# A change to a kernel

A Trainium2 kernel in Tile. Each change is traced through the code before it is run; then its result is given, and at the end why.

## The inputs

From the reference program:

~~~python
D_MODEL = 1024
BATCH = 1
SEQ = 256
DEPTH = 2
HEAD_DIM = 64
ROPE_THETA = 10000.0
NORM_EPS = 1e-6
D_FF = 4 * D_MODEL
Q_BLOCK = 128
A_HEADS = D_MODEL // (2 * HEAD_DIM)
IDX_HEADS = 4
DSA_TOPK = 256
B_HEADS = D_MODEL // (2 * HEAD_DIM)
B_KV_GROUPS = 2
CMP_BLOCK = 32
CMP_STRIDE = 16
CMP_HIDDEN = 256
SLC_BLOCK = 64
SLC_TOPN = 16
WINDOW = 512
C_HEADS = D_MODEL // (2 * HEAD_DIM)
EVEN_SPLITS = (A_HEADS * HEAD_DIM, HEAD_DIM, HEAD_DIM, IDX_HEADS * HEAD_DIM, HEAD_DIM, IDX_HEADS, B_HEADS * HEAD_DIM, 6 * B_KV_GROUPS * HEAD_DIM, 3 * B_HEADS)
EVEN_IN = sum(EVEN_SPLITS)
EVEN_MIX = (A_HEADS + B_HEADS) * HEAD_DIM
ODD_MIX = C_HEADS * 2 * HEAD_DIM
ODD_IN = 3 * ODD_MIX
N_MIXERS = 2
N_POOL_LAYERS = (DEPTH + 1) // 2
N_MOBA_LAYERS = DEPTH // 2
POOL_WINDOWS = (2, 4, 8, 16)
N_POOL_GROUPS = len(POOL_WINDOWS)
POOL_GROUP = D_MODEL // N_POOL_GROUPS
N_HEADS = D_MODEL // HEAD_DIM
MOBA_BLOCK = 256
MOBA_TOPK = 3
Q_CHUNK = 128
NUM_BUCKETS = 32
EPS = 1e-6
def setup_inputs(seed=0):
    out = dict(first_inputs(seed))
    for name, value in second_inputs(seed + 1).items():
        if name != "x":
            out[name + "_2"] = value
    return out
def setup_inputs(seed=0):
    import zlib
    import numpy as np
    out = dict(_drawn_inputs(seed))
    spreads = {}
    factors = {'even_cmp_pe': 8.0,
     'odd_lambda': 8.0,
     'norm_mix_2': 8.0,
     'norm_mlp_2': 4.654,
     'pool_scale_2': 4.25,
     'norm_final_2': 7.892,
     'rel_bias_2': 4.937}
    for name, (base, spread) in spreads.items():
        noise = np.random.default_rng([zlib.crc32(name.encode()), seed]).standard_normal(out[name].shape)
        drawn = base * np.exp(spread * noise) if base else spread * noise
        out[name] = jnp.asarray(drawn.astype(out[name].dtype))
    for name, factor in factors.items():
        out[name] = (out[name] * factor).astype(out[name].dtype)
    return out
~~~

## The kernel

This version passes the check below. Parts that the changes do not touch are left out, as marked.

~~~python
import math
from collections import deque
from contextlib import ExitStack
import concourse.bass as bass
import concourse.tile as tile
from concourse import mybir
from concourse._compat import with_exitstack
F32 = mybir.dt.float32
F32R = mybir.dt.float32r
BF16 = mybir.dt.bfloat16
I32 = mybir.dt.int32
AF = mybir.ActivationFunctionType
ALU = mybir.AluOpType
AX = mybir.AxisListType
D = 1024
T = 256
NK = 8
EPS = 1e-6
NEG = -1e30
LAMBDA_INIT = 0.8 - 0.6 * math.exp(-0.3)
C0_W = 476
K_ID, K_C, K_S, K_CM, K_M2, K_BM, K_SUM = 0, 128, 256, 384, 414, 798, 806
K_END = 838
V_MIX0, V_MIX1, V_MLP0, V_MLP1, V_FIN, V_MIX0B, V_MIX1B, V_MLP0B, V_MLP1B, V_PS, V_FINB = range(11)
PIECE, PIECE_ATT, RAW_RING, WP_RING = 1024, 512, 4, 3
AHEAD = 2
SUMS_AT, ROWS_AT, HID_AT, HOOK_AT = 9, 3, 10, 8
# ... lines 28 to 30 left out
TURN = ((1.46, 6.0), (0.0, 6.25), (0.0, 3.2))
OFF_RING = (("w1", 0, 0), ("w1", 0, 1), ("w1", 1, 0))
VEC_EVAC = ((), (0,), (0,))
ORDER0 = (("c", 0), ("c", 1), ("c", 3), ("c", 2), ("w1", 0), ("w1", 1), ("c", 4))
FILL0 = (0.0, 0.33, 5.4, 0.0)
CMP_WAIT = 1.02
QA_P = "am"
QB_P = "tm"
QI_P = "aa"
CMP_P = "tmpmam"
SCC_P = "am"
CPS_P = "ap"
ADD_QI = "GV"
ADD_QB = "GV"
ADD_QA = "GV"
ADD_D = "GG"
NSA_V = (6, 7, 9, 10, 11)
DSA_G = (2, 3, 4, 6, 7)
F_TOPK = 4.04
F_L0 = (3, (17, 0.3, 0.05), (22, 0.0, 0.74), (99, 0.0, 1.3))
F_DIFF = (2, (5, 1.4, 2.5), (15, 0.3, 0.6), (99, 0.6, 0.6))
TURN1 = (8.5, 1.64)
SUBLN_LAG = 2
F_MOBA = (2, (8, 0.48, 2.56), (16, 0.6, 0.6), (99, 0.6, 0.6))
class Background:
    def __init__(self):
        self.q = []
    def add(self, gen, front=False):
        e = [gen, 0.0]
        self.q.insert(0 if front else len(self.q), e)
        return e
    def elapse(self, us):
        for e in self.q:
            e[1] -= us
    def step(self):
# ... lines 66 to 80 left out
        return v
    def fill(self, us):
        while us > 0 and any(e[1] <= 0 for e in self.q):
            us -= self.step()
    def finish(self, e=None):
        while self.q if e is None else any(o is e for o in self.q):
            self.step()
@with_exitstack
def two_blocks_kernel(ctx: ExitStack, tc: tile.TileContext, A, out):
    nc = tc.nc
    ctx.enter_context(tc.manual_schedule())
    pool = lambda name, bufs, **k: ctx.enter_context(tc.tile_pool(name=name, bufs=bufs, **k))
    const = pool("const", 1)
    big = pool("big", 1)
    rawp = pool("rawp", RAW_RING)
# ... lines 96 to 99 left out
    PS = bass.MemoryType.PSUM
    acc_p = pool("acc_p", 4, space=PS)
    mm_p = pool("mm_p", 2, space=PS)
# ... lines 103 to 105 left out
    PP = dict(t=tp_p, p=pv_p, m=mm_p, a=acc_p)
    V, S, G, PE = nc.vector, nc.scalar, nc.gpsimd, nc.tensor
    bg = Background()
    fill = bg.fill
    def act(o, i, func=AF.Copy, **k):
        S.activation(o, i, func, **k)
    def tt(o, a, b, op, eng=None):
        (eng or V).tensor_tensor(o, a, b, op=op)
    def stt(o, a, s, b, op0, op1, **k):
        V.scalar_tensor_tensor(o, a, s, b, op0=op0, op1=op1, **k)
    def ts(o, a, s0, s1, op0, op1=None):
        if op1 is None:
            V.tensor_scalar(o, a, s0, None, op0=op0)
        else:
            V.tensor_scalar(o, a, s0, s1, op0=op0, op1=op1)
    def w2k(dt=F32, n=512, name="w2k"):
        return work.tile([128, n], dt, tag="w2k", name=name)
    def sm(n, tag, bufs=4):
        return small.tile([128, n], F32, tag=tag, bufs=bufs, name=tag)
    def att(n, name, dt=F32):
        return big.tile([128, n], dt, tag=name, name=name)
    def mm(ps, a, b, start, stop):
        PE.matmul(ps, a, b, start=start, stop=stop, skip_group_check=True)
    def mm3(ps, a, b, first, last):
        mm(ps, a[0], b[0], first, False)
        mm(ps, a[0], b[1], False, False)
        mm(ps, a[1], b[0], False, last)
    x = big.tile([128, NK, T], F32, name="x")
    xh = big.tile([128, NK, T + 2], F32R, name="xh")
    xl = big.tile([128, NK, T + 2], F32R, name="xl")
    vecs = const.tile([128, 11, 8], F32, name="vecs")
    kc = const.tile([128, K_END], F32, name="kc")
# ... lines 138 to 141 left out
    ones = const.tile([128, 128], F32, name="ones")
    pet = const.tile([128, 2, 16], F32, name="pet")
    w2t = const.tile([128, 2, 2, 64], F32, name="w2t")
    subg = const.tile([128, 1], F32, name="subg")
    bmod = const.tile([128, 96], F32, name="bmod")
    ccol = const.tile([128, 8], F32, name="ccol")
    cact = const.tile([128, D], F32, name="cact")
    mod = const.tile([128, 96], F32, name="mod")
    items = []
    def want(key, ap, n=2048):
        items.append((key, ap, n))
# ... lines 153 to 160 left out
    def want_mlp(name, up, down, o):
        for s in range(16 + AHEAD):
            if s < 16:
                want((name, "u", s), up[o + s])
            if s >= AHEAD:
                want((name, "d", s - AHEAD), down[o + s - AHEAD])
# ... lines 167 to 185 left out
    class Weights:
        def __init__(self):
            self.raw, self.hl = {}, {}
            self.cur = -1
            self.i = self.o = 0
            self.lows = deque()
            self.size = PIECE
            self.next = 0
            self.plain = [k[0] == "w1" for k, _, _ in items]
            self.off = {}
        def load(self):
            while self.next < len(items) and items[self.next][0] in OFF_RING:
                self.next += 1
            if self.next < len(items):
                i, (_, ap, n) = self.next, items[self.next]
                self.raw[i] = rawp.tile([128, 2048], F32, tag="raw", name="raw")
                nc.sync.dma_start(self.raw[i][:, :n], ap)
            self.next += 1
        def load_off(self, key, parts):
            i = next(i for i, it in enumerate(items) if it[0] == key)
            o = 0
            for t in parts:
                nc.sync.dma_start(t, items[i][1][:, o:o + t.shape[1]])
                o += t.shape[1]
            self.off[key] = parts
        def high(self):
# ... lines 212 to 217 left out
            if o == 0:
                self.hl[i] = (wp.tile([128, 2048], F32R, tag="whi", name="whi"),
                              wp.tile([128, 2048], F32R, tag="wlo", name="wlo"))
# ... lines 221 to 223 left out
        def low(self):
            i, o, e = self.lows.popleft()
            hi, lo = self.hl[i]
            tt(lo[:, o:e], self.raw[i][:, o:e], hi[:, o:e].bitcast(F32), ALU.subtract)
            if e == items[i][2]:
                del self.raw[i]
                self.load()
        def piece(self):
            self.high()
            if len(self.lows) > 1:
                self.low()
        def progress(self, frac):
            t = self.cur
            for _ in range(WP_RING - 1):
                t += 1
                while t < len(items) and self.plain[t]:
                    t += 1
            while self.i < len(items) and (self.i < t or (self.i == t and self.o < frac * items[t][2])):
                self.piece()
            if frac == 1.0:
                while self.lows:
                    self.low()
        def get(self, *key):
            self.cur += 1
            assert items[self.cur][0] == key, (items[self.cur][0], key)
            while self.i <= self.cur:
                self.high()
            while self.lows and self.lows[0][0] <= self.cur:
                self.low()
            self.hl.pop(self.cur - 1, None)
            if self.raw.pop(self.cur - 1, None) is not None:
                self.load()
            n = items[self.cur][2]
            if self.plain[self.cur]:
                ts_ = self.off.get(key) or [self.raw[self.cur]]
                m = ts_[0].shape[1] // 256
                return lambda k: ts_[k // m][:, k % m * 256:(k % m + 1) * 256]
            return [t[:, :n] for t in self.hl[self.cur]]
    W = Weights()
    class Modulation:
        def __init__(self):
            self.t, self.n = {}, 0
        def load(self, i):
            if i < 96:
                self.t[i] = gp.tile([128, D], F32, tag="graw", name="graw")
                nc.sync.dma_start(self.t[i], A["w_mod"][i])
        def start(self):
            t = sm(8, "silu", 1)
            act(t, ccol, AF.Exp, scale=-1.0)
            yield -1.0
            ts(t, t, 1.0, None, ALU.add)
            V.reciprocal(t, t)
            tt(t, t, ccol, ALU.mult)
            yield -1.5
            for h in range(2):
                act(cact[:, h * 512:(h + 1) * 512], as_rows(t[:, 4 * h:4 * h + 4], 4))
                yield 0.9
        def step(self):
            i = self.n
            if i < 96:
                self.n += 1
                raw = self.t.pop(i)
                stt(raw, raw, 1.0, cact, ALU.mult, ALU.mult, accum_out=mod[:, i:i + 1])
                self.load(i + 2)
    M = Modulation()
    def scaled_split(k, g):
        scaled_high(k, g)
        scaled_low(k, g)
    def scaled_high(k, g):
        act(xh[:, k, :T], x[:, k, :], AF.Copy, scale=g)
    def scaled_low(k, g):
        stt(xl[:, k, :T], x[:, k, :], g, xh[:, k, :T].bitcast(F32), ALU.mult, ALU.subtract)
    def rsqrt(ss, n, scale):
        v = sm(8, "rs_v")[:, :n]
        ts(v, ss, scale, EPS, ALU.mult, ALU.add)
        return rsqrt_of(v, n)
    def rsqrt_of(v, n):
        t = sm(8, "rs_t")[:, :n]
        y = sm(8, "rs_y")[:, :n]
        ts(t.bitcast(I32), v.bitcast(I32), 1, None, ALU.logical_shift_right)
        ts(y.bitcast(I32), t.bitcast(I32), -1.0, float(0x5f3759df), ALU.mult, ALU.add)
        ts(v, v, -0.5, None, ALU.mult)
        for _ in range(3):
            tt(t, y, y, ALU.mult)
            tt(t, t, v, ALU.mult)
            stt(y, t, 1.5, y, ALU.add, ALU.mult)
        return y
    def ps_tile(p, name):
        return p.tile([128, 512], F32, tag={acc_p: "acc", mm_p: "mm", tp_p: "tp", pv_p: "pv"}[p], name=name)
    def as_rows(r, n, p=tp_p):
        ps = ps_tile(p, "rw")
        for i in range(n):
            PE.transpose(ps[:, i * 128:(i + 1) * 128], r[:, i:i + 1].to_broadcast([128, 128]), ident)
        return ps[:, :n * 128]
    def pair(j):
        return x[:, 2 * j:2 * j + 2, :].rearrange("p a t -> p (a t)")
    class Stats:
        def __init__(self, w=None, p=tp_p, join=True):
            self.ps, self.w, self.sq, self.p, self.join = None, w, {}, p, join
            self.m = 1 if w is None else w.shape[2]
        def square(self, j):
            self.sq[j] = w2k(name="sq")
            act(self.sq[j], pair(j), AF.Square)
            if j and self.join and self.w is None:
                self.add(j, G)
                if j == 3:
                    tt(self.sq[0][:, :T], self.sq[0][:, :T], self.sq[0][:, T:], ALU.add, G)
        def add(self, j, eng):
            tt(self.sq[0], self.sq[0], self.sq.pop(j), ALU.add, eng)
        def sum(self, j):
# ... lines 334 to 339 left out
            m = self.m
            joined = self.join and self.w is None
            for i in range(1 if joined else 2):
                wk = ones[:, 0:1] if self.w is None else self.w[:, 2 * j + i, :]
                for b in range(2):
                    mm(self.ps[:, b * m:(b + 1) * m], sq[:, i * T + b * 128:i * T + (b + 1) * 128], wk,
                       first and i == 0 and b == 0, not self.sq and (joined or i == 1))
        def sums(self):
            for j in range(4):
                self.sum(j)
        def cols(self):
            return self.ps[:, :2 * self.m]
        def rstd(self, name):
            y = small.tile([128, 2], F32, tag=name, bufs=1, name=name)
            V.tensor_copy(y, rsqrt(self.cols(), 2, 1.0 / D))
            return y
    def run(gen, at=None):
        n = 0
        while True:
            try:
                next(gen)
            except StopIteration as e:
                return e.value
            n += 1
            if at and n in at:
                at[n]()
    def g_tok(key, w):
        ps = [acc_p.tile([128, 512], F32, tag="acc", name="pj") for _ in range(2)]
        m = min(NK, 2048 // w)
        for it in range(NK // m):
            hi, lo = (t.rearrange("p (k n) -> p k n", k=m) for t in W.get(*key, it))
            for kk in range(m):
                k = m * it + kk
                for b in range(2):
                    sl = slice(b * 128, (b + 1) * 128)
                    mm3(ps[b][:, :w], (xh[:, k, sl], xl[:, k, sl]), (hi[:, kk, :], lo[:, kk, :]),
                        k == 0, k == NK - 1)
                    W.progress((2 * kk + b + 1) / (2 * m))
                    yield 0.65 * w / 512
        return ps
    def g_ch(*key, pools=None, shift=False):
        hi, lo = (t.rearrange("p (k m n) -> p k m n", k=8, m=2) for t in W.get(*key))
        if shift:
            ps = [ps_tile(p, "pc") for p in pools]
            n = T + 2
            dst = [t[:, :n] for t in ps]
        else:
            ps = ps_tile(pools or mm_p, "pc")
            n = T
            dst = [ps[:, m * T:(m + 1) * T] for m in range(2)]
        for k in range(NK):
            for m in range(2):
                mm3(dst[m], (hi[:, k, m, :], lo[:, k, m, :]), (xh[:, k, :n], xl[:, k, :n]),
                    k == 0 and (shift or m == 0), k == NK - 1)
                W.progress((2 * k + m + 1) / 16)
                yield 0.33
        return ps
    class Gather:
        def __init__(self, n):
            self.n, self.i = n, 0
            self.ps = None
        def gen(self, key, parts):
            hi, lo = (t.rearrange("p (k m n) -> p k m n", k=2, m=8) for t in W.get(*key))
            if self.ps is None:
                self.ps = [acc_p.tile([128, 512], F32, tag="acc", name="dn") for _ in range(4)]
# ... lines 405 to 408 left out
            for n, (kk, m) in enumerate(order):
                mm3(self.ps[m // 2][:, (m % 2) * T:(m % 2 + 1) * T], (hi[:, kk, m, :], lo[:, kk, m, :]),
                    parts[kk], first and kk == 0 and m % 2 == 0, last and kk == 1)
                W.progress((n + 1) / 16)
                yield 0.33
    def shifted(ps, rb, scale, o):
        t = w2k(name="sc")
        bias = sm(2, "bias")
        for m in range(2):
            sl = slice(m * T, (m + 1) * T)
            tt(t[:, sl], ps[m][:, :T], rb, ALU.mult)
            ts(bias[:, m:m + 1], ps[m][:, T:T + 1], scale or 1.0, None, ALU.mult)
        for m in range(2):
            sl = slice(m * T, (m + 1) * T)
            act(o[:, sl], t[:, sl], AF.Identity if scale else AF.Relu, bias=bias[:, m:m + 1], scale=scale or 1.0)
    def mlp(name, st, shift, hook=lambda s, part: None):
# ... lines 425 to 427 left out
        def sums():
            st.sums()
            R["r"] = rsqrt(st.cols(), 2, 1.0 / D)
        def rows():
            rb = R["rb"] = att(T, "rb")
            V.tensor_copy(rb, as_rows(R["r"], 2, acc_p))
            hidden(0)
        def hidden(s):
            ps = P.pop(s)
            r = w2k(name="r")
            if shift:
                shifted(ps, R["rb"], None, r)
            else:
                stt(r.rearrange("p (a t) -> p a t", a=2), ps.rearrange("p (a t) -> p a t", a=2), 0.0, b2(R["rb"]),
                    ALU.max, ALU.mult)
            hh = w2k(F32R, name="hh")
            act(hh, r, AF.Square)
            act(r, r, AF.Square)
            parts[s] = (hh, r)
        def lower(s):
            hh, r = parts[s]
            hl = w2k(F32R, name="hl")
            tt(hl, r, hh.bitcast(F32), ALU.subtract)
            parts[s] = [(hh[:, i * T:(i + 1) * T], hl[:, i * T:(i + 1) * T]) for i in range(2)]
        P = {}
        for s in range(16 + AHEAD):
            if s < 16:
                if shift:
                    pools = (acc_p, acc_p) if s == 2 else (tp_p, pv_p) if s % 2 else (mm_p, mm_p)
                else:
                    pools = pv_p if s == 2 else mm_p
                at = {1: {SUMS_AT: sums}, 2: {ROWS_AT: rows, HID_AT: lambda: (lower(0), hidden(1))}}
                at = at.get(s, {HOOK_AT: lambda: hook(s, 0)})
                P[s] = run(g_ch(name, "u", s, pools=pools, shift=shift), at)
                if s >= 2:
                    hidden(s)
# ... lines 464 to 471 left out
    def b2(r):
        return r[:, None, :].to_broadcast([128, 2, T])
    def rope(ps, c0, nh, Ct, St, o, eng=G, mul=V):
        v = ps[:, c0:c0 + nh * 64].rearrange("p (h d) -> p h d", d=64)
        t1 = w2k(name="t1")[:, :nh * 64].rearrange("p (h d) -> p h d", d=64)
        t2 = w2k(name="t2")[:, :nh * 64].rearrange("p (h d) -> p h d", d=64)
        tt(t1, v, Ct[:, None, :].to_broadcast([128, nh, 64]), ALU.mult, mul)
        tt(t2[:, :, 0:32], v[:, :, 32:64], St[:, None, 0:32].to_broadcast([128, nh, 32]), ALU.mult, mul)
        tt(t2[:, :, 32:64], v[:, :, 0:32], St[:, None, 32:64].to_broadcast([128, nh, 32]), ALU.mult, mul)
        tt(o.rearrange("p (h d) -> p h d", d=64), t1, t2, ALU.add, eng)
    def transposes(srcs, dst, p=tp_p):
        for i in range(0, len(srcs), 2):
            n = min(2, len(srcs) - i)
            ps = ps_tile(p, "tps")
            for j in range(n):
                for b in range(2):
                    PE.transpose(ps[:, j * T + b * 128:j * T + (b + 1) * 128], srcs[i + j][b], ident)
            act(dst[:, i * T:(i + n) * T], ps[:, :n * T])
    def scale_p(p, r, eng=V):
        eng.tensor_scalar(p[:, 0:256], p[:, 0:256], r[:, 1:2], None, op0=ALU.mult)
        eng.tensor_scalar(p[:, 256:384], p[:, 256:384], r[:, 0:1], None, op0=ALU.mult)
    class Unit:
        def __init__(self, q, k, tb, norm=None, fin=None, vec_evac=False, before=None, eng=V):
            self.q, self.k, self.tb, self.norm, self.fin = q, k, tb, norm, fin
            self.vec_evac, self.before, self.eng = vec_evac, before, eng
        def scores(self):
            ps = self.ps = mm_p.tile([128, 512], F32, tag="mm", name="sc")
            mm(ps[:, 0:256], self.q[:, 128:256], self.k, True, True)
            mm(ps[:, 256:384], self.q[:, 0:128], self.k[:, 0:128], False, True)
        def top(self):
            self.p = w2k(name="p")
            self.nm = sm(2, "nm")
            for i, (sl, b) in enumerate(zip((slice(256, 384), slice(0, 256)), self.tb)):
                V.tensor_tensor_reduce(self.p[:, sl], self.ps[:, sl], b, -1.0, 3e38, ALU.add, ALU.min,
                                       self.nm[:, i:i + 1])
        def exp(self):
            self.l = sm(2, "l")
            for i, sl in enumerate((slice(256, 384), slice(0, 256))):
                act(self.p[:, sl], self.p[:, sl], AF.Exp, scale=-1.0, bias=self.nm[:, i:i + 1],
                    accum_out=self.l[:, i:i + 1])
        def normalise(self):
            r = sm(2, "r")
            V.reciprocal(r, self.l)
            if self.norm is None:
                scale_p(self.p, r, self.eng)
            else:
                self.p = self.norm(self.p, r)
        def transpose(self):
            self.tps = None
            if self.p is not None:
                p = self.p
                ps = self.tps = tp_p.tile([128, 512], F32, tag="tp", name="pT")
                PE.transpose(ps[:, 0:128], p[:, 256:384], ident)
                PE.transpose(ps[:, 128:256], p[:, 0:128], ident)
                PE.transpose(ps[:, 256:384], p[:, 128:256], ident)
        def evac(self):
            if self.tps is not None:
                self.pT = w2k(name="pTs")
                if self.vec_evac:
                    V.tensor_copy(self.pT[:, 0:384], self.tps[:, 0:384])
                else:
                    act(self.pT[:, 0:384], self.tps[:, 0:384])
    post = deque()
    def attend(units, d, *fs):
        n = len(units)
        assert d >= 2
        for i in range(n + d + 1):
            f1, f2 = next(f[1:] for f in fs if i < f[0])
            if i < n:
                if units[i].before:
                    units[i].before()
                units[i].scores()
                bg.elapse(0.75)
            fill(f1)
            if d <= i < n + d:
                units[i - d].transpose()
                bg.elapse(0.35)
            if i < n:
                units[i].top()
            if d <= i < n + d:
                units[i - d].evac()
            if i < n:
                units[i].exp()
            if 1 <= i <= n:
                units[i - 1].normalise()
            if post:
                post.popleft()()
            if i > d and units[i - d - 1].fin:
                units[i - d - 1].fin(units[i - d - 1])
                bg.elapse(0.7)
            fill(f2)
        while post:
            post.popleft()()
            fill(f1 + f2)
    def pv_pair(ps, pTs, vs, first, last):
        for i in range(2):
            mm(ps[64 * i:64 * i + 64, 0:T], vs[i][0], pTs[i][:, 0:256], first, False)
        for i in range(2):
            mm(ps[64 * i:64 * i + 64, 128:256], vs[i][1], pTs[i][:, 256:384], False, last)
    def o_split(ps, oh, ol):
        act(oh, ps)
        tt(ol, ps, oh.bitcast(F32), ALU.subtract)
        return oh, ol
    def o_tiles():
        return [big.tile([128, 4, T], F32R, tag=t, name=t) for t in ("opA", "opB")]
# ... lines 577 to 579 left out
    def tok_tabs(r):
        tabs = small.tile([128, 4, 2, 64], F32, tag="tabs", bufs=1, name="tabs")
        for b in range(2):
            for i, (t, f) in enumerate(((ropeC, 1.0), (ropeS, 1.0), (ropeC, 0.125), (ropeS, 0.125))):
                ts(tabs[:, i, b, :], t[:, b, :], r[:, b:b + 1], f, ALU.mult, ALU.mult)
        return tabs
    def rope8(ps, tabs, t0, add="GG"):
        ro = []
        for b in range(2):
            o = w2k(name="ro")
            rope(ps[b], 0, 8, tabs[:, t0, b, :], tabs[:, t0 + 1, b, :], o, V if add[b] == "V" else G)
            ro.append(o)
        return lambda n0, n1: [[ro[b][:, 128 * i:128 * i + 128] for b in range(2)] for i in range(n0, n1)]
# ... lines 593 to 596 left out
    W.raw[0] = rawp.tile([128, 2048], F32, tag="raw", name="raw")
# ... lines 598 to 602 left out
    W.raw[1] = rawp.tile([128, 2048], F32, tag="raw", name="raw")
# ... lines 604 to 623 left out
    for ps in run(g_tok(("c", 0), C0_W)):
# ... lines 625 to 630 left out
    wi = small.tile([128, 2, 4], F32, tag="wi", bufs=1, name="wi")
    gate = small.tile([128, 2, 24], F32, tag="gate", bufs=1, name="gate")
# ... lines 633 to 635 left out
    kct = small.tile([128, 32], F32, tag="kct", bufs=1, name="kct")
# ... lines 637 to 639 left out
    tops = att(1024, "dv1")
    sc, selw, pct = tops[:, 0:384], tops[:, 384:768], tops[:, 768:1024]
    qb = att(1024, "dq0")
    qa = att(1024, "dk0")
    vsw_osw = att(1024, "dv0")
    vsw = vsw_osw[:, 0:512].rearrange("p (b d) -> p b d", b=2)
    L, late = {}, []
    osw = [l0[:, 1152 + 256 * c:1408 + 256 * c] for c in range(3)] + [vsw_osw[:, 512:768]]
    def g_turned(ps, t0, dst, flag, lead, wait, pools, add):
        if lead:
            yield -lead
        t = rope8(ps, L["tabs"], t0, add)
        yield -wait
        for i in range(2):
            transposes(t(2 * i, 2 * i + 2), dst[i], pools[i])
            yield 0.44
        L[flag] = True
    halves_of = lambda t: (t[:, 0:512], t[:, 512:1024])
    def g_main():
        hps = None
        for key in ORDER0[1:]:
            if key[0] == "w1":
                c = key[1]
                while not L.get("X"):
                    yield -0.3
                if hps is None:
                    hps = mm_p.tile([128, 512], F32, tag="mm", name="hps")
                for it in range(2):
                    w1 = W.get(*key, it)
                    for kk in range(8):
                        k = 8 * it + kk
                        j = 32 * (k % 4)
                        mm(hps[j:j + 32, c * 256:(c + 1) * 256], L["X"][c][:, 32 * k:32 * k + 32],
                           w1(kk), c == 0 and k < 4, k >= 12)
                        W.progress((kk + 1) / 8)
                        if k % 4 == 3:
                            yield 0.43
                if c:
                    L["cmp"] = bg.add(g_cmp(hps), True)
                continue
            c = key[1]
            ps = yield from g_tok(key, 256 if c == 3 else 512)
            if c == 1:
                bg.add(g_turned(ps, 0, (qi, l0[:, 512:1024]), "qi", *TURN[0], [PP[c] for c in QI_P], ADD_QI), True)
                W.load_off(("w1", 0, 0), [z_raw[:, 2048:4096]])
                W.load_off(("w1", 0, 1), [gp.tile([128, D], F32, tag="graw", name="graw") for _ in range(2)])
                W.load_off(("w1", 1, 0), [att(1024, t) for t in ("opA", "opB")])
            elif c == 3:
# ... lines 688 to 693 left out
    def g_prep():
        yield -PREP0
        kik = work.tile([128, 512], F32, tag="w2k", name="kik")
# ... lines 697 to 701 left out
        for c, src in ((0, L["kcr"]), (1, L["vct"])):
            dd = work.tile([128, 512], F32, tag="w2k", name="dd")
# ... lines 704 to 713 left out
        for c in range(2):
# ... lines 715 to 720 left out
            X = xw[:, 512 * c:512 * c + 512].rearrange("p (k m) -> p k m", k=16)[:, :, 0:30].rearrange(
# ... lines 722 to 731 left out
        L["X"] = Xs
    def g_cmp(hps):
        act(gate, gate, AF.Exp, scale=-1.0)
        ts(gate, gate, 1.0, None, ALU.add)
        V.reciprocal(gate, gate)
        hsb = w2k(name="hsb")
        act(hsb, hps)
        yield -1.0 * CMP_WAIT
        htp = ps_tile(PP[CMP_P[0]], "htp")
        for f in range(4):
            mm(htp[:, 32 * f:32 * f + 32], hsb[:, 128 * f:128 * f + 128], kc[:, K_SUM:K_SUM + 32], f == 0, True)
        hv = lambda t: t[:, 0:128].rearrange("p (a n) -> p a n", a=4)[:, :, 0:30]
        hx = w2k(name="hx")
# ... lines 745 to 760 left out
        for g in range(2):
            for f in range(2):
                mm(cps[half_rows[g], 0:15], w2t[:, 0, f, :], hx[:, 32 * f + 15 * g:32 * f + 15 * g + 15],
                   f == 0, f == 1)
        V.tensor_copy(kct[:, 0:15], cps[:, 0:15])
        vps = ps_tile(PP[CMP_P[2]], "vps")
        for f in range(2):
            mm(vps[0:120, 0:64], hrep[:, f].rearrange("p g j n -> p (g j n)"), w2t[:, 1, f, :], f == 0, f == 1)
        tt(vcz[0:120], vps[0:120, None, 0:64].to_broadcast([120, 8, 64]),
           kc[0:120, K_BM:K_BM + 8, None].to_broadcast([120, 8, 64]), ALU.mult)
# ... lines 771 to 775 left out
        for g in range(2):
            rows = half_rows[g]
            ps = ps_tile(PP[SCC_P[g]], "scc")
            for j in range(4):
                mm(ps[32 * j:32 * j + 32, 0:T], kct[rows, :], qb[rows, j * T:(j + 1) * T], True, True)
            act(st_[:, g * T:(g + 1) * T], ps[:, 0:T])
        yield 0.9
        yield -1.0 * CMP_WAIT
        ps = ps_tile(PP[CMP_P[3]], "scT")
# ... lines 785 to 806 left out
        ps = ps_tile(PP[CMP_P[4]], "pcT")
# ... lines 808 to 819 left out
    def compressed(ps, c, first):
        for g in range(2):
            mm(ps[half_rows[g], 0:T], vcz[0:120, c + 4 * g, :], pct[0:120, 0:T], first, True)
    bg.add(g_main())
    fill(FILL0[0])
# ... lines 825 to 834 left out
        ps, r = proj0[b], rt[:, b:b + 1]
# ... lines 836 to 840 left out
        ps, r = proj0[b], rt[:, b:b + 1]
# ... lines 842 to 850 left out
    topb = small.tile([128, 384], F32, tag="topb", bufs=1, name="topb")
    dsa_bias = topb[:, 256:384], topb[:, 0:256]
    def g_top():
# ... lines 854 to 857 left out
        for h in range(4):
            rows = half_rows[h % 2]
            q = qi[rows, (h // 2) * T:(h // 2 + 1) * T]
            ps = mm_p.tile([128, 512], F32, tag="mm", name="sci")
            mm(ps[:, 0:256], q[:, 128:256], ki[rows, :], True, True)
            mm(ps[:, 256:384], q[:, 0:128], ki[rows, 0:128], False, True)
            rl = w2k(name="rl")
            act(rl[:, 0:384], ps[:, 0:384], AF.Relu)
            yield 0.65
            yield -1.0
            for b, sl in ((1, halves[0]), (0, halves[1])):
                if h == 0:
                    ts(sc[:, sl], rl[:, sl], wi[:, b, 0:1], None, ALU.mult)
                else:
                    stt(sc[:, sl], rl[:, sl], wi[:, b, h:h + 1], sc[:, sl], ALU.mult, ALU.add)
# ... lines 873 to 892 left out
    def part(c, ps, oh, ol):
        parts[c] = o_split(ps, oh, ol)
        if c % 2:
            i = next(outs)
            assert i == c // 2
            bg.add(ga.gen(("out0", i), [parts[c - 1], parts[c]]))
    def nsa_units():
        us = []
        O = {}
        for c in range(4):
            for i, kk in ((1, ks), (2, kw)):
                for g in range(2):
                    def norm(p, r, c=c, g=g, i=i):
                        tt(r, r, gv[:, :, c + 4 * g, i], ALU.mult, G)
                        scale_p(p, r, V if 4 * c + 2 * (i - 1) + g in NSA_V else G)
                        return p
                    def fin(u, c=c, i=i):
                        if i == 1:
                            O[c] = pv_p.tile([128, 512], F32, tag="pv", name="o")
# ... lines 912 to 929 left out
    def dsa_units():
        us = []
        for c in range(4):
            for g in range(2):
                def fin(u, c=c):
                    ps = pv_p.tile([128, 512], F32, tag="pv", name="o")
                    pv_pair(ps, [u.peer.pT, u.pT], [[va[:, b, :] for b in range(2)]] * 2, True, True)
                    part(4 + c, ps[:, :T], xh[:, c, :T], xl[:, c, :T])
# ... lines 938 to 944 left out
    def sparse_ready():
        while not L.get("bias") or not L.get("qa"):
            bg.step()
        if L.get("silu") is None:
            L["silu"] = bg.add(M.start(), True)
    attend(nsa_units() + dsa_units(), *F_L0)
    bg.finish()
    def res_plain(ga, g, st):
        for j in range(5):
            if j < 4:
                tt(pair(j), ga.ps[j], pair(j), ALU.add)
                for k in (2 * j, 2 * j + 1):
                    scaled_high(k, g[:, k:k + 1])
                st.square(j)
            if j:
                for k in (2 * j - 2, 2 * j - 1):
                    scaled_low(k, g[:, k:k + 1])
        return st
    def mod_step(s, part):
        if s > 2 and (part < 2 or s % 2):
            M.step()
# ... lines 966 to 973 left out
    L = {}
    def g_d(half, j):
        ps = yield from g_tok(("d", half, j), 512)
        if j == 2:
# ... lines 978 to 993 left out
    TB = att(4096, "z").rearrange("p (h j) -> p h j", h=16)
    def t5_bias():
        ps = tp_p.tile([128, 512], F32, tag="tp", name="t5")
        mm(ps[0:16, 0:384], rbt, oht[0], True, True)
        tv = w2k(name="tv")
        tt(tv[0:16, 0:384], ps[0:16, 0:384], oht[1][0:16, :], ALU.add)
        tdr = dram.tile([16, 128, 384], F32, name="tdr")
        G.dma_start(tdr, tv[0:16, None, 0:384].to_broadcast([16, 128, 384]))
        G.dma_start(TB, bass.AP(tensor=tdr.tensor, offset=tdr.offset + 127,
                                ap=[[383, 128], [128 * 384, 16], [1, 256]]))
# ... lines 1004 to 1023 left out
    def diff_units(half):
        us = []
        vd = dT[half, "v"].rearrange("p (b d) -> p b d", b=2)
        B = {}
        def subln(hp):
            osb, sq = B[hp]
            def d1():
                ps = pv_p.tile([128, 512], F32, tag="pv", name="oss")
                for i in range(4):
                    mm(ps[:, i:i + 1], sq[:, i * 128:(i + 1) * 128], ones[:, 0:1], i == 0, True)
                B["r", hp] = rsqrt(ps[:, 0:4], 4, 1.0 / 128)
            def d2():
                stt(osb, osb, gsub, as_rows(B["r", hp], 4), ALU.mult, ALU.mult)
                oh, ol = (t[:, 2 * hp:2 * hp + 2, :T] for t in ((opA, opB) if half == 0 else (xh, xl)))
                o3 = osb.rearrange("p (a t) -> p a t", a=2)
                act(oh, o3)
                tt(ol, o3, oh.bitcast(F32), ALU.subtract)
                oparts.append([(oh[:, i, :], ol[:, i, :]) for i in range(2)])
                bg.add(ga.gen(("out1", 2 * half + hp), oparts[-1]))
            post.append(d1)
            post.extend([lambda: None] * SUBLN_LAG)
            post.append(d2)
        for h in range(4):
            for c in range(2):
                def norm0(p, r, key=h):
                    for sl, i in ((slice(0, 256), 1), (slice(256, 384), 0)):
                        act(p[:, sl], p[:, sl], AF.Copy, scale=r[:, i:i + 1])
                    B["p", key] = p
                    return None
                def norm1(p, r, key=h):
                    p0 = B.pop(("p", key))
                    nl = sm(2, "nl")
                    ts(nl, r, nlam, None, ALU.mult)
                    for sl, i in ((slice(0, 256), 1), (slice(256, 384), 0)):
                        stt(p0[:, sl], p[:, sl], nl[:, i:i + 1], p0[:, sl], ALU.mult, ALU.add)
                    return p0
                def fin(u, h=h):
# ... lines 1061 to 1063 left out
                    osb, sq = B[hp]
                    if half:
                        bg.finish(rest[2])
                    ps = pv_p.tile([128, 512], F32, tag="pv", name="o")
                    mm(ps[:, 0:T], vd[:, 0, h * 128:(h + 1) * 128], u.pT[:, 0:256], True, False)
                    mm(ps[:, 128:256], vd[:, 1, h * 128:(h + 1) * 128], u.pT[:, 256:384], False, True)
                    act(osb[:, hh * T:(hh + 1) * T], ps[:, 0:T])
                    act(sq[:, hh * T:(hh + 1) * T], ps[:, 0:T], AF.Square)
                    if hh:
                        subln(hp)
                rows = half_rows[c]
                us.append(Unit(dT[half, "q"][rows, h * T:(h + 1) * T], dT[half, "k"][rows, h * T:(h + 1) * T], causal,
                               norm=norm1 if c else norm0, fin=fin if c else None,
                               before=(lambda: bg.finish(rest[1])) if half else None))
        return us
    post.append(t5_bias)
    attend(diff_units(0) + diff_units(1), *F_DIFF)
    bg.finish()
    fw = small.tile([128, 8, 2], F32, tag="fw", bufs=1, name="fw")
# ... lines 1083 to 1087 left out
    def mods_of(l):
        ml = mod[:, 48 * l:48 * l + 48]
        tt(ml, ml, bmod[:, 48 * l:48 * l + 48], ALU.add)
        m = ml.rearrange("p (s k) -> p s k", k=8)
        a1, a2 = sm(8, f"a1_{l}", 1), sm(8, f"a2_{l}", 1)
        stt(a1, m[:, 1, :], 1.0, vecs[:, V_MIX0B + l, :], ALU.add, ALU.mult)
        stt(a2, m[:, 4, :], 1.0, vecs[:, V_MLP0B + l, :], ALU.add, ALU.mult)
        return a1, m[:, 0, :], m[:, 2, :], a2, m[:, 3, :], m[:, 5, :]
    MM = {}
    ga1, gps = sm(8, "ga1", 1), sm(8, "gps", 1)
    srh, srl = (t.rearrange("p a t -> p (a t)").rearrange("p (k n) -> p k n", k=8) for t in o_tiles())
    def mods0(s, part):
        mod_step(s, part)
        if s == 14 and part == 1:
            MM[0] = mods_of(0)
            a1, sh1, g1 = MM[0][:3]
            tt(ga1, a1, vecs[:, V_FIN, :], ALU.mult)
            tt(gps, g1, vecs[:, V_PS, :], ALU.mult)
            act(srh, sh1[:, :, None].to_broadcast([128, 8, 128]))
            tt(srl, sh1[:, :, None].to_broadcast([128, 8, 128]), srh.bitcast(F32), ALU.subtract)
    def mods1(s, part):
        mod_step(s, part)
        if s == 15 and part == 2:
            MM[1] = mods_of(1)
    g = mlp("mlp1", res_plain(ga, vecs[:, V_MLP1, :], Stats(p=acc_p)), False, mods0)
    def shift_cols(sh):
        sh2 = sh[:, :, None].to_broadcast([128, 8, 2])
        act(xh[:, :, T:], sh2)
        tt(xl[:, :, T:], sh2, xh[:, :, T:].bitcast(F32), ALU.subtract)
    def res_gated(ps, gvec, a, sh, st):
        if sh is not None:
            shift_cols(sh)
        for k in range(NK + 1):
            if k < NK:
                stt(x[:, k, :], ps[k // 2][:, k % 2 * T:(k % 2 + 1) * T], gvec[:, k:k + 1], x[:, k, :],
                    ALU.mult, ALU.add)
                if a is not None:
                    scaled_high(k, a[:, k:k + 1])
            if k and a is not None:
                scaled_low(k - 1, a[:, k - 1:k])
            if k % 2:
                st.square(k // 2)
        return st
    _, _, _, a2, sh2, g2 = MM[0]
    stf = res_plain(g, ga1, Stats(fw, p=acc_p))
    hi, lo = (t.rearrange("p (g k n) -> p g k n", g=4, k=2) for t in W.get("pool"))
    z = [att(1024, f"d{n}0") for n in "qk"]
    zps, zsh = [], []
    def z_products(gg):
        zps.append([ps_tile(p, "zp") for p in ((mm_p, mm_p), (tp_p, pv_p))[gg]])
        for e in range(2):
            g_ = 2 * gg + e
            for kk in range(2):
                k = 2 * g_ + kk
                for b in range(2):
                    sl = slice(b * 128, (b + 1) * 128)
                    mm3(zps[gg][b][:, e * 256:(e + 1) * 256], (xh[:, k, sl], xl[:, k, sl]),
                        (hi[:, g_, kk, :], lo[:, g_, kk, :]), e == 0 and kk == 0, kk == 1)
    def z_shift(gg):
        ps = ps_tile(acc_p, "zs")
        for e in range(2):
            g_ = 2 * gg + e
            for kk in range(2):
                k = 2 * g_ + kk
                mm3(ps[:, e * 256:(e + 1) * 256], (srh[:, k, :], srl[:, k, :]),
                    (hi[:, g_, kk, :], lo[:, g_, kk, :]), e == 0 and kk == 0, kk == 1)
        zsh.append(w2k(name="zsh"))
        act(zsh[gg], ps)
# ... lines 1156 to 1168 left out
    rw = w2k(name="rw")[:, :T]
    act(rw, as_rows(r4, 2, acc_p))
    z_shift(1)
    for k in range(4, NK):
        tt(x[:, k, :], x[:, k, :], rw, ALU.mult, G)
    for gg in range(2):
        for b in range(2):
            stt(z[b][:, gg * 512:(gg + 1) * 512], zps[gg][b], r4[:, 2 + b:3 + b], zsh[gg], ALU.mult, ALU.add)
        if gg == 0:
            for k in range(4):
                stt(x[:, k, :], x[:, k, :], vecs[:, V_FIN, k:k + 1], rw, ALU.mult, ALU.mult)
    yps = [ps_tile(p, "yp") for p in (acc_p, acc_p, acc_p, tp_p)]
    for j in range(4):
        for i in range(2):
            o = (2 * j + i) * 128
            pm = pmt[j // 2][:, j % 2, :]
            mm(yps[j][:, i * T:i * T + 144], z[0][:, o:o + 128], pm[:, 0:144], i == 0, False)
            mm(yps[j][:, i * T + 128:(i + 1) * T], z[1][:, o:o + 128], pm[:, 144:272], False, True)
    g = mlp("mlp2", res_gated(yps, gps, a2, sh2, Stats(p=acc_p)), True, mods1)
    a1, sh1, g1, a2, sh2, _ = MM[1]
    st = res_gated(g.ps, g2, a1, sh1, Stats(p=acc_p))
    opA, opB = o_tiles()
    dT = {(h, n): att(1024, f"d{n}{h}") for h in range(2) for n in "qkv"}
    R = {}
    def sums():
        st.sums()
        R["r"] = rsqrt(st.cols(), 2, 1.0 / D)
    def rows():
        R["rb"] = att(T, "rb")
        V.tensor_copy(R["rb"], as_rows(R["r"], 2, acc_p))
    mn = {}
    def normed_in_place(k):
        if k < NK:
            t = mn[k] = w2k(name="mn")[:, :T]
            stt(t, x[:, k, :], a1[:, k:k + 1], R["rb"], ALU.mult, ALU.mult)
            act(xh[:, k, :T], t, AF.Identity, bias=sh1[:, k:k + 1])
        if k:
            stt(xl[:, k - 1, :T], mn.pop(k - 1), sh1[:, k - 1:k], xh[:, k - 1, :T].bitcast(F32),
                ALU.add, ALU.subtract)
    pools = ((mm_p, mm_p), (tp_p, pv_p), (acc_p, acc_p), (acc_p, acc_p))
    P = []
    for w in range(2):
        for i in range(2):
            n = 2 * w + i
            at = {1: {SUMS_AT: sums}, 2: {ROWS_AT: rows},
                  3: {2 * k + 2: lambda k=k: normed_in_place(k) for k in range(NK)}}.get(n)
            P.append(run(g_ch("qk", 0, w, i, pools=pools[n], shift=True), at))
            if n >= 2:
                for m in ((0, 1, 2) if n == 2 else (3,)):
                    shifted(P[m], R["rb"], 1.0 if m // 2 else 0.125,
                            dT[0, "qk"[m // 2]][:, m % 2 * 512:(m % 2 + 1) * 512])
    normed_in_place(NK)
    def g_qk(half):
        for w in range(2):
            for i in range(2):
                ps = yield from g_ch("qk", half, w, i)
                act(dT[half, "qk"[w]][:, i * 512:(i + 1) * 512], ps, AF.Copy, scale=1.0 if w else 0.125)
    def g_v(half):
        ps = yield from g_tok(("v", half), 512)
        for b in range(2):
            act(dT[half, "v"][:, b * 512:(b + 1) * 512], ps[b])
    e = [bg.add(t) for t in (g_v(0), g_qk(1), g_v(1))]
    bg.finish(e[0])
    ga = Gather(4)
    parts = []
    def moba_units(half):
        us = []
        vd = dT[half, "v"].rearrange("p (b d) -> p b d", b=2)
        oh, ol = (opA, opB) if half == 0 else (xh, xl)
        for c in range(4):
            for g in range(2):
                def fin(u, c=c):
                    bg.finish(e[2 * half])
                    ps = pv_p.tile([128, 512], F32, tag="pv", name="o")
                    pv_pair(ps, [u.peer.pT, u.pT],
                            [[vd[:, b, (2 * c + g) * 64:(2 * c + g + 1) * 64] for b in range(2)] for g in range(2)],
                            True, True)
                    parts.append(o_split(ps[:, :T], oh[:, c, :T], ol[:, c, :T]))
                    if c % 2:
                        i = 2 * half + c // 2
                        bg.add(ga.gen(("o2", i), parts[2 * i:2 * i + 2]))
                rows = half_rows[g]
                u = Unit(dT[half, "q"][rows, c * T:(c + 1) * T], dT[half, "k"][rows, c * T:(c + 1) * T],
                         (TB[:, 8 * half + 2 * c + g, 128:256], TB[:, 8 * half + 2 * c + g, :]), fin=fin if g else None, vec_evac=g in VEC_EVAC[2],
                         before=(lambda: bg.finish(e[1])) if half else None)
                if g:
                    u.peer = us[-1]
                us.append(u)
        return us
    attend(moba_units(0) + moba_units(1), *F_MOBA)
    bg.finish()
    g = mlp("mlp3", res_gated(ga.ps, g1, a2, sh2, Stats(p=acc_p)), True)
    st = Stats(p=acc_p, join=False)
    g2 = MM[1][5]
    xgs = [w2k(name="xg") for _ in range(4)]
    xt = [[ps_tile(p, "xt") for p in ps] for ps in ((mm_p, mm_p), (tp_p, pv_p))]
    for j in range(4):
        for k in (2 * j, 2 * j + 1):
# ... lines 1267 to 1289 left out
def _consts():
# ... lines 1291 to 1297 left out
    C = np.concatenate([cos, cos], 1).reshape(2, 128, 64).transpose(1, 0, 2)
# ... lines 1299 to 1327 left out
def _arrays(i):
    import numpy as np
    c = np.ascontiguousarray
    def vec(a):
        return a.reshape(8, 128).T
    def up(w):
        return w.reshape(8, 128, -1, 2, 128).transpose(2, 1, 0, 3, 4).reshape(-1, 128, 2048)
    def rows(w):
        return w.reshape(-1, 2, 128, 1024).transpose(0, 2, 1, 3).reshape(-1, 128, 2048)
    def tok(w, m=2):
        n = w.shape[1]
        return w.reshape(m, 8 // m, 128, n).transpose(0, 2, 1, 3).reshape(m, 128, 8 // m * n)
    k, t5, pm = _consts()
    A = {"consts": k, "t5": t5, "pool_m": pm}
# ... lines 1342 to 1383 left out
def kernel(**inputs):
    import numpy as np
    import concourse.bacc as bacc
    from concourse.bass_utils import run_bass_kernel_spmd
    arrays = _arrays({n: np.asarray(a) for n, a in inputs.items()})
    nc = bacc.Bacc("TRN2", target_bir_lowering=False, num_devices=1)
    A, feed = {}, {}
    for n, a in arrays.items():
        feed[f"in_{n}_dram"] = a
        A[n] = nc.dram_tensor(f"in_{n}_dram", a.shape, mybir.dt.from_np(a.dtype), kind="ExternalInput").ap()
    out = nc.dram_tensor("out_0_dram", (2, 128, D), F32, kind="ExternalOutput").ap()
# ... lines 1395 to 1400 left out
~~~

## The check

Each version is built for the chip and then run in the instruction-level simulator with its race detector on. The run must end, and the outputs must be finite and agree with the reference within bounds. A version can fail by a data race, a semaphore race, a deadlock, NaN or inf, wrong values, a read of memory that it has not written, or a refusal by the build. The simulator fills memory that was never written with NaN and refuses most reads of bytes that still belong to an earlier tile. Tile gives a tile its slot at its first write; tiles of one tag take their slots in the order in which the code first writes them, while other ready work may be reordered; a deadlock over slots is found when the kernel is built.

## Change 1, to the kernel above

~~~diff
--- before.py
+++ after.py
@@ -494,10 +494,14 @@
         def __init__(self, q, k, tb, norm=None, fin=None, vec_evac=False, before=None, eng=V):
             self.q, self.k, self.tb, self.norm, self.fin = q, k, tb, norm, fin
             self.vec_evac, self.before, self.eng = vec_evac, before, eng
-        def scores(self):
-            ps = self.ps = mm_p.tile([128, 512], F32, tag="mm", name="sc")
-            mm(ps[:, 0:256], self.q[:, 128:256], self.k, True, True)
-            mm(ps[:, 256:384], self.q[:, 0:128], self.k[:, 0:128], False, True)
+        def scores(self, other):
+            us = self, other
+            for u in us:
+                u.ps = mm_p.tile([128, 512], F32, tag="mm", name="sc")
+            for u in us:
+                mm(u.ps[:, 0:256], u.q[:, 128:256], u.k, True, True)
+            for u in us:
+                mm(u.ps[:, 256:384], u.q[:, 0:128], u.k[:, 0:128], False, True)
         def top(self):
             self.p = w2k(name="p")
             self.nm = sm(2, "nm")
@@ -537,17 +541,19 @@
         assert d >= 2
         for i in range(n + d + 1):
             f1, f2 = next(f[1:] for f in fs if i < f[0])
-            if i < n:
-                if units[i].before:
-                    units[i].before()
-                units[i].scores()
-                bg.elapse(0.75)
+            pair = units[i:i + 2] if i % 2 == 0 else []
+            for u in pair:
+                if u.before:
+                    u.before()
             fill(f1)
+            if pair:
+                pair[0].scores(pair[1])
+                bg.elapse(0.5)
             if d <= i < n + d:
                 units[i - d].transpose()
                 bg.elapse(0.35)
-            if i < n:
-                units[i].top()
+            for u in pair:
+                u.top()
             if d <= i < n + d:
                 units[i - d].evac()
             if i < n:
@@ -663,7 +669,7 @@
                 while not L.get("X"):
                     yield -0.3
                 if hps is None:
-                    hps = mm_p.tile([128, 512], F32, tag="mm", name="hps")
+                    hps = acc_p.tile([128, 512], F32, tag="acc", name="hps")
                 for it in range(2):
                     w1 = W.get(*key, it)
                     for kk in range(8):
@@ -1221,7 +1227,7 @@
     def g_qk(half):
         for w in range(2):
             for i in range(2):
-                ps = yield from g_ch("qk", half, w, i)
+                ps = yield from g_ch("qk", half, w, i, pools=acc_p)
                 act(dT[half, "qk"[w]][:, i * 512:(i + 1) * 512], ps, AF.Copy, scale=1.0 if w else 0.125)
     def g_v(half):
         ps = yield from g_tok(("v", half), 512)
~~~

### Trace

1. The hunks, in order.
 - `Unit.scores(self, other)` takes two tiles of tag "mm" (`mm_p`, 2 slots) and issues four matmuls: u0 wide, u1 wide, u0 narrow, u1 narrow.
 - `attend` forms `pair` on even `i`, runs both `before` hooks, moves `fill(f1)` ahead of the scores, elapses 0.5 per pair instead of 0.75 per unit, and calls both `top()`s in the even trip.
 - `hps` in `g_main` moves from "mm" to "acc" (4 slots).
 - `g_qk` passes `pools=acc_p` to `g_ch`.

2. Trips of `attend`. With n = 16 and d = 2, i = 0 takes units 0 and 1, i = 1 has an empty `pair`, i = 2 takes units 2 and 3, and i = 14 takes units 14 and 15. At i = 16 to 18 the slice `units[16:18]` is empty, and `if pair:` skips. Could `pair[1]` be missing? Only for an odd n. `diff_units` gives 4 × 2 per half and `moba_units` the same. `nsa_units` loops 4 × 2 × 2 and `dsa_units` 4 × 2 as far as printed; their ends are left out. All these counts are even.

3. The name `pair` also belongs to the outer `pair(j)` used by `Stats.square` and `res_plain`. The assignment makes it local to `attend`, whose body never calls `pair(j)`. The other functions keep the outer binding.

4. Use before definition. At odd i, `units[i].exp()` reads `self.p` and `self.nm`. For unit 1 both were written by `top()` at i = 0, and `exp` runs at i = 1. Unit 0 runs `top` and `exp` in trip 0. `normalise` for unit i-1 still follows its `exp`, and `transpose` at i+d follows that. Every producer precedes its reader under the same attribute.

5. The score banks. Each [128, 512] F32 tile is 2 KiB, one bank. In u0's bank the order is start on columns 0:256, then no start on 256:384. The Trainium skill's PSUM page says `first_mm` clears the bits of the whole bank on the written quadrants, so the second matmul overwrites. Could u1's start, issued between them, clear u0's bits? It clears only its own bank, and the two tiles hold different slots. The values are unchanged.

6. Row tiles. In MoBA, `rows = half_rows[g]`, so the two units of a pair normally use different halves of the array rows, and their matmuls may run together. The PSUM page forbids different row tiles writing one bank × quadrant at the same time. Here u0 writes only bank A and u1 only bank B. A bank changes hands only after its earlier tile's reader has run: the slot release makes the PE wait for `top` on the Vector engine, and that `top` itself waited for both matmuls. While `top` of u0 reads A, the PE may still write B, a different bank. No collision follows.

7. Both "mm" slots are now needed at once. Suppose a background generator holds an "mm" tile across a yield. Then u1's wide matmul waits for that slot, its reader stands behind u1's `top` in a queue, and the build finds a cycle. Printed holders:
 - Old `hps` was held over many yields, and old `g_qk` for 16 yields per tile; both now leave "mm".
 - `sci` in `g_top` is read by `act(rl...)` before the next yield.
 - `transposes(..., p)` writes and evacuates without a yield, so the "m" in `QA_P` and `QB_P` is brief.
 - The "scc" tile on "m" is copied out by `act(st_...)` in the same loop trip.
 - `cps` and "scT" of `g_cmp` have lines around them left out; no printed yield separates a write of `cps` from `V.tensor_copy(kct...)`.
 - Between the scores and the two tops, `attend` calls no `fill`; only `transpose` on "tp" comes between.
 So each printed pair is read before background work is issued again, and no printed holder crosses.

8. `hps` in "acc". Does it overfill the 4 slots? At its first write, c = 1, 3 and 2 have been projected. X requires `g_prep`, which takes its input from c = 0. c = 2's two banks may still await `rope8`. That is 2 + 1 = 3, and a query-index transpose on "a" makes 4, read at once by its own `act`.
 After the last `w1` key, `bg.add(g_cmp(hps), True)` is queued but `g_main` goes straight on into `g_tok(("c", 4), ...)`. It writes `ps[0]` before yielding, while `hps` is still unread. Tiles get slots at first write, and `g_tok` yields after b = 0, so the worst case is c = 2's 2 + 1 + 1 = 4. `g_cmp` sits at the front and its first run issues `act(hsb, hps)`; by then c = 2's banks have also had the eight yields of the `w1` part in which to be roped. The choice inside `step` is left out. On the printed queue order, no slot waits for a later reader.

9. `Gather.gen` takes all 4 "acc" slots and keeps them until the residual. Could layer 0's gather start before `hps` is released? `gen` is first added, at the back, only after `part` of c = 1, whose attention output needs the `pct` that `g_cmp` makes after reading `hps`. The later lines of `fin` are left out, but the gate written in `g_cmp` is computed right where `hps` is copied. The smaller elapse (0.5 per pair against 1.5) delays sleeping generators, so query-A transposes on "a" come somewhat later relative to the gather. `sparse_ready` steps until `L["qa"]` before the sparse units, and c = 4 stands ahead of the gather in the queue. This margin depends on unseen `step` and stays a risk, not a finding.

10. `g_qk` on "acc". `pools or mm_p` yields `acc_p`, a key of the tag dictionary in `ps_tile`; with shift false, one tile results. Its wide evacuation `act(dT..., ps, ...)` comes before the next `g_ch`. Queue: `g_v(0)`, `g_qk(1)`, `g_v(1)`, then gathers. `g_v(0)` is finished before `attend`. `g_qk` needs one slot and `g_v(1)` two, and `g_qk` yields only positive costs, so it never sleeps behind a gather. The half-1 units also call `bg.finish(e[1])`. The `P[2]` and `P[3]` tiles, which used all four acc slots, are read by `shifted` beforehand.

11. SBUF slots. `top` of the odd unit now allocates its `p` one trip earlier. After the tops of even i with d = 2, units i-1, i, i+1 are live: one more "w2k" tile than before. With d = 3 it is again one more. The "nm" tag has 4 slots; at i = 2, units 2 and 3 take two while units 0 and 1 have already been read by `exp` at i = 0 and 1, so it suffices. The buffer count of `work` is left out, so the "w2k" total cannot be formed. The background rope tiles held over `yield -wait` share that tag, which makes this the thinnest unproved margin.

12. Moved `fill(f1)` and hooks. Both hooks run before the fill and before any score, so q, k and bias of both units are at least as ready as before. In MoBA both units of a pair belong to one half (8 units per half, even), so the hook at i = 8 covers units 8 and 9. `transpose` still uses "tp" with its evacuation in the same trip and no fill between. `fin` order on "pv" is unchanged.

13. Weighing. No printed line produces a wrong value, unordered access or unwritten read. The riskiest new access is u1's wide matmul taking the second "mm" slot; it is closed by both tops following before any fill, and by `hps` and `g_qk` having left that tag. The remaining danger is a slot deadlock over "w2k" or "acc" through left-out lines. The forecast is a pass.

Verdict before the run: it passes the check (chance of passing: 66 in 100).

### Result

The version passed the check. It also gave the right result on a Trainium2 chip.

## Why change 1 passed

A near version deadlocked:

~~~text
DeadlockException: Deadlock detected!
Tile scT_850 (needed by I-851, InstMatmult from kernel.py::793) is waiting for a slot of tag 'mm' of pool 'mm_p' (bufs=2); all of that tag's slots are held by sc_844, sc_845.
Tile raw_1000 (needed by I-1001, InstDMACopy from kernel.py::202) is waiting for a slot of tag 'raw' (without tag= or offset=, a tile's tag is its name) of pool 'rawp' (bufs=4); all of that tag's slots are held by raw_598, raw_657, raw_714, raw_842.
If the tiles on a line above must be live at the same time, raise bufs= for their tag or give some of them another tag.
  line 1400, in kernel: with tile.TileContext(nc) as tc:
~~~

From that version to this one:

~~~diff
--- before.py
+++ after.py
@@ -542,16 +542,17 @@
         for i in range(n + d + 1):
             f1, f2 = next(f[1:] for f in fs if i < f[0])
-            if i < n and i % 2 == 0:
-                for u in units[i:i + 2]:
-                    if u.before:
-                        u.before()
-                units[i].scores(units[i + 1])
-                bg.elapse(0.75)
+            pair = units[i:i + 2] if i % 2 == 0 else []
+            for u in pair:
+                if u.before:
+                    u.before()
             fill(f1)
+            if pair:
+                pair[0].scores(pair[1])
+                bg.elapse(0.5)
             if d <= i < n + d:
                 units[i - d].transpose()
                 bg.elapse(0.35)
-            if i < n:
-                units[i].top()
+            for u in pair:
+                u.top()
             if d <= i < n + d:
                 units[i - d].evac()
@@ -669,5 +670,5 @@
                     yield -0.3
                 if hps is None:
-                    hps = mm_p.tile([128, 512], F32, tag="mm", name="hps")
+                    hps = acc_p.tile([128, 512], F32, tag="acc", name="hps")
                 for it in range(2):
                     w1 = W.get(*key, it)
@@ -1227,5 +1228,5 @@
         for w in range(2):
             for i in range(2):
-                ps = yield from g_ch("qk", half, w, i)
+                ps = yield from g_ch("qk", half, w, i, pools=acc_p)
                 act(dT[half, "qk"[w]][:, i * 512:(i + 1) * 512], ps, AF.Copy, scale=1.0 if w else 0.125)
     def g_v(half):
~~~

The easiest place to break is the "mm" tag: `mm_p` has two slots, and `scores` now takes both for one pair. In program order, while the pair holds both slots, nothing else may first write an "mm" tile that the Vector engine reads ahead of the pair's `top` calls.

The near version broke this. It ran `units[i].scores(units[i + 1])`, then `fill(f1)`, then only `units[i].top()`. The fill could advance `g_cmp`, whose "scT" tile comes from `PP[CMP_P[3]]`; `CMP_P = "tmpmam"` makes that `mm_p`. The message says exactly this: scT_850, needed by I-851, waits while sc_844 and sc_845 hold all slots. The Vector engine's read of scT stands ahead of their releasing `top` calls in the code, one of which comes a whole trip later, and `manual_schedule` fixes that order, so the wait cannot end. The raw_1000 line is likely a consequence: the weight ring stops behind the same cycle.

This version runs `fill(f1)` first, then `pair[0].scores(pair[1])`, then `for u in pair: u.top()`. Only `transpose`, on "tp", stands between, so no background tile is first written while a pair is open. At odd trips both tops have already been issued.

Moving `hps` and the `g_qk` tiles to "acc" removes two holders that span yields. Their failure alone is not run, and this message names neither. The rule comes from the message and the check's slot rule; the version also gave the right result on the chip.

The trace in hindsight. The forecast was right. Step 7 decided it: no fill runs between the scores and the two tops, and no printed holder stays open across them. It did not single out "scT" as the tile that the old position of the fill would admit.

Step 11 is false where it says "units i-1, i, i+1 are live" for d = 2. In `diff_units`, `norm0` keeps the p of unit i-2 in `B["p", key]` until `norm1` runs in `normalise` of trip i, after the tops, so four are live there. The increase of one still holds.

Step 12 overstates where it says that the inputs of both units are "at least as ready as before". The odd unit's scores and `top` now come before `fill(f2)` of the even trip instead of after it, so only the hooks and the work issued earlier guard its inputs. The pass shows that these suffice.

Steps 7, 8, 9 and 11 rested partly on left-out lines. The pass settles the doubts about "w2k" space, the "acc" order around `hps`, and the shorter elapse.

To carry over. When a change makes one step take every slot of a PSUM tag, check that no background work that can first write that tag is issued between that step and the last read that frees the slots.
